# Transformer layer with convolution and gating mixers and routed expert MLPs

A Trainium2 kernel in Tile, and a series of changes to it. Each change is traced through the code, then its result is given.

The kernel mixes 512 tokens through convolution and spatial-gating branches, then routes each token to two of 32 experts. Experts are ranked by token count: `kr` is each expert's rank, `Pm` is the permutation from expert to rank, and the first NS ranks are experts whose weights load before the ranking is known. For each position in `order`, Pool gathers token rows by `gi`, PE runs `up` and `down`, and, except at the last NLATE positions, Pool scatters results into `yd` by `si`. SP streams expert weights in the order of `loads` into nine slots of the pool `m2`, handed out by `rot`, and Tile makes each new tile wait for the readers of the tile before it in its slot. Counts above a rank's capacity set `over`, for which `overflow()` processes the remaining tokens in up to NOV pieces.

## The inputs

The reference program's inputs, by name, type and shape:

~~~text
x: float32 [1, 512, 1024]
norm_mix_g: float32 [1, 1024]
w_in: float32 [1, 1024, 6144]
b_in: float32 [1, 6144]
conv_w: float32 [1, 31, 1024]
conv_b: float32 [1, 1024]
conv_ln_g: float32 [1, 1024]
conv_ln_b: float32 [1, 1024]
w_conv_out: float32 [1, 1024, 1024]
b_conv_out: float32 [1, 1024]
sg_ln_g: float32 [1, 1024]
sg_ln_b: float32 [1, 1024]
w_sg: float32 [1, 8, 128, 128]
b_sg: float32 [1, 8, 128]
w_sg_out: float32 [1, 1024, 1024]
b_sg_out: float32 [1, 1024]
w_out: float32 [1, 1024, 1024]
b_out: float32 [1, 1024]
norm_ffn_g: float32 [1, 1024]
w_router_group: float32 [1, 1024, 4]
b_router_group: float32 [1, 4]
w_router_expert: float32 [1, 1024, 32]
b_router_expert: float32 [1, 32]
w_expert_gate: float32 [1, 32, 1024, 512]
w_expert_up: float32 [1, 32, 1024, 512]
w_expert_down: float32 [1, 32, 512, 1024]
norm_final_g: float32 [1024]
~~~

## The kernel

This version passes the check below. Parts that the changes do not touch are left out, as marked.

~~~python
from contextlib import ExitStack
import numpy as np
import concourse.bass as bass
import concourse.tile as tile
from concourse import mybir
F32 = mybir.dt.float32
FR = mybir.dt.float32r
I32 = mybir.dt.int32
F16 = mybir.dt.float16
AF = mybir.ActivationFunctionType
ALU = mybir.AluOpType
AX = mybir.AxisListType
PSUM = bass.MemoryType.PSUM
DRAM = bass.MemoryType.DRAM
T, D, NB, KT, H, CW = 512, 1024, 4, 8, 8, 31
NE, NG, EPG, DE = 32, 4, 8, 512
NCH = 36
NS, NBIG, DEEP, NLATE, LATE_AT = 2, 8, 2, 3, -16
NOV, NMID = 14, 18
ORDER = "tsb" * 6 + "t" * 8 + "s" * 4
PJ = (2, 4, 6)
DJ = [j for j in range(8) if j not in PJ]
CN = 96 + CW * len(DJ) + 32 * len(PJ)
EPS = 1e-6
PAD = CW - 1
BIG = 1.0e30
(V_BA1, V_BA2, V_BU, V_BGB, V_BGA, V_BCO, V_BSO, V_CB, V_CG, V_CBB, V_SG, V_SB) = range(12)
R_GM, R_BV, R_GF, R_BO, R_GN, R_BS, R_BR = (0, 1024, 2048, 3072, 4096, 5120, 6144)
ROWS = 6144 + 36
def pack(x, norm_mix_g, w_in, b_in, conv_w, conv_b, conv_ln_g, conv_ln_b, w_conv_out, b_conv_out,
# ... lines 31 to 36 left out
    def proj(w):
        return w[0].reshape(KT, 128, 8, 128).transpose(2, 1, 0, 3)
    def chunk(t0, t1):
        return np.concatenate([t0, t1], axis=2).reshape(128, 2048)
    wco, wso = proj(a["w_conv_out"]), proj(a["w_sg_out"])
    ch = [chunk(win[0, j], win[1, j]) for j in range(8)]
    tok = lambda w: [w.reshape(KT, 128, D)[kh * 4:kh * 4 + 4, :, c * 512:c * 512 + 512].transpose(1, 0, 2).reshape(128, 2048)
                     for c in range(2) for kh in range(2)]
    ch += tok(a["w_in"][0][:, 3 * D:4 * D])
# ... lines 46 to 51 left out
    bi = a["b_in"][0].reshape(6, 8, 128)
    vec = lambda n: a[n][0].reshape(8, 128)
    vs = [bi[0], bi[1], bi[2], bi[5], bi[4], vec("b_conv_out"), vec("b_sg_out"), vec("conv_b"),
          vec("conv_ln_g"), vec("conv_ln_b"), vec("sg_ln_g"), vec("sg_ln_b")]
# ... lines 56 to 70 left out
def body(tc, nc, d, out, dbg=None):
    es = ExitStack()
    pe, act, dve, pool, sp = nc.tensor, nc.scalar, nc.vector, nc.gpsimd, nc.sync
    dbg = dbg or {}
    x, wmix, cst, rows, wsg, wexp = (d[k] for k in ("x", "wmix", "cst", "rows", "wsg", "wexp"))
    def mk(name, bufs=1, **k):
        return es.enter_context(tc.tile_pool(name=name, bufs=bufs, **k))
    keep = mk("keep")
    mp, mq = ExitStack(), ExitStack()
    big = mq.enter_context(tc.tile_pool(name="big", bufs=6))
    wsp = mq.enter_context(tc.tile_pool(name="wsp", bufs=3))
    stg = mq.enter_context(tc.tile_pool(name="stg", bufs=2))
    tmp = mp.enter_context(tc.tile_pool(name="tmp", bufs=2, side="right"))
    ddr = mk("ddr", space=DRAM)
    es.enter_context(tc.manual_schedule())
    h2d = ddr.tile([T, D], F32, name="h2d")
    yd = ddr.tile([2 * T, D], F32, name="yd")
    yo = ddr.tile([2 * T, D], F32, name="yo")
    ident = keep.tile([128, 128], F32, name="ident")
    cs = keep.tile([128, CN + KT * 36], F32, name="cs")
    eps = keep.tile([128, 1], F32, name="eps")
# ... lines 92 to 94 left out
    cpw = cs[:, CN - 32 * len(PJ):CN].rearrange("p (j q) -> p j q", q=32)
    def rowb(c0, n):
        return bass.AP(tensor=rows.tensor, offset=rows.offset + c0, ap=[[0, 128], [1, n]])
    def rsqrt(dst, v, tmp, scale=1.0):
        act.activation(dst, v, AF.Sqrt, bias=eps, scale=scale)
        newton(dst, v, tmp, scale)
    def newton(dst, v, tmp, scale):
        dve.tensor_scalar(tmp, v, scale, EPS, ALU.mult, ALU.add)
        dve.reciprocal(dst, dst)
        dve.scalar_tensor_tensor(tmp, dst, -0.5, tmp, ALU.mult, ALU.mult)
        dve.tensor_tensor(tmp, tmp, dst, ALU.mult)
        dve.scalar_tensor_tensor(dst, tmp, 1.5, dst, ALU.add, ALU.mult)
    ps = mk("ps", 6, space=PSUM)
    ps2 = mk("ps2", 2, space=PSUM)
    def acc():
        return ps.tile([128, 512], F32, name="acc", tag="acc")
    def aux():
        return ps2.tile([128, 512], F32, name="aux", tag="aux")
    F, HI, LO = {}, {}, {}
    def stage(i):
        if i < NCH:
            F[i] = stg.tile([128, 2048], F32, name=f"f{i}", tag="f")
            sp.dma_start(F[i], wmix[i])
    def split_into(i, src, np_, he=None):
        hl = wsp.tile([128, 2, 2048], FR, name=f"hl{i}", tag="hl")
# ... lines 120 to 132 left out
        if np_:
            pool.tensor_tensor(LO[i][:, n:], src[:, n:], h[:, n:], ALU.subtract)
    def split(i, np_=1024, he=None):
        if i < NCH:
            split_into(i, F[i], np_, he)
    def w3(i):
        r = lambda t: t.rearrange("p (k c) -> p k c", k=4 if 8 <= i < 12 or i >= 32 else KT)
        return r(HI[i]), r(LO[i])
    xs = big.tile([128, NB, D], F32, name="xs", tag="st")
    gr = tmp.tile([1, D], F32, name="gr", tag="wg", bufs=1)
# ... lines 143 to 151 left out
    vali = keep.tile([128, 8], F32, name="vali")
    slot = keep.tile([128, 128], F32, name="slot")
    i8 = keep.tile([128, NOV], F32, name="i8")
    for t_, pat, base, mul in ((vali, [[128, 8]], 1, 1), (slot, [[1, 128]], 0, 0), (i8, [[1, NOV]], 0, 0)):
        pool.iota(t_, pattern=pat, base=base, channel_multiplier=mul, allow_small_or_imprecise_dtypes=True)
    dve.tensor_scalar(ident, slot, 1.0, vali[:, 0:1], ALU.add, ALU.is_equal)
    desc = keep.tile([128, NE], F32, name="desc")
    pool.iota(desc, pattern=[[-1, NE]], base=NE, channel_multiplier=0, allow_small_or_imprecise_dtypes=True)
    dve.tensor_scalar(desc, desc, 1.0 / 64, None, ALU.mult)
    kre, kce, hf01 = (keep.tile([128, n], F32, name=q) for q, n in (("kre", NE), ("kce", 2), ("hf01", 1)))
    dve.tensor_copy(kre, desc)
    dve.tensor_scalar(kre[:, :NS], desc[:, :NS], 4096.0, None, ALU.add)
    dve.tensor_scalar(kce[:, 0:1], vali[:, 0:1], -1.0 / 64, (NE + 1) / 64.0, ALU.mult, ALU.add)
    dve.tensor_scalar(kce[:, 1:2], vali[:, 0:1], NS + 0.5, 4096.0, ALU.is_le, ALU.mult)
    dve.tensor_tensor(kce[:, 0:1], kce[:, 0:1], kce[:, 1:2], ALU.add)
    dve.tensor_scalar(hf01, vali[:, 0:1], 64.5, None, ALU.is_ge)
    ones = keep.tile([128, 128], F32, name="ones")
    pool.memset(ones, 1.0)
    capr = keep.tile([128, NE], F32, name="capr")
    pool.memset(capr[:, :NBIG], 128.0)
    pool.memset(capr[:, NBIG:NMID], 64.0)
    pool.memset(capr[:, NMID:], 32.0)
    qt4 = keep.tile([128, 1], F32, name="qt4")
    dve.tensor_scalar(qt4, vali[:, 0:1], 32.5, None, ALU.is_ge)
    for q in (64.5, 96.5):
        dve.scalar_tensor_tensor(qt4, vali[:, 0:1], q, qt4, ALU.is_ge, ALU.add)
    gp = [aux(), aux()]
    for hf in range(2):
        pe.matmul(gp[hf], ones[:1], gr[:, hf * 512:hf * 512 + 512], start=True, stop=True)
    sel = keep.tile([128, 32], F32, name="sel")
# ... lines 182 to 184 left out
    tri16 = keep.tile([128, 128], F16, name="tri16")
    ones16 = keep.tile([128, 128], F16, name="ones16")
    ecol = keep.tile([NE, 128], F16, name="ecol")
    dve.tensor_scalar(ecol, slot[:NE], 0.0, vali[:NE, 0:1], ALU.mult, ALU.add)
    dve.tensor_scalar(tri16, slot, 1.0, vali[:, 0:1], ALU.add, ALU.is_gt)
    pool.memset(ones16, 1.0)
    st = tmp.tile([128, 3 * NB + 1], F32, name="st1", tag="st1", bufs=1)
    act.activation(st[:, 3 * NB:], eps, AF.Sqrt)
    def pair(name, dt=FR):
        return [big.tile([128, KT, T], dt, name=f"{name}{q}", tag="st") for q in range(2)]
    hT = pair("hT")
    cA, cY = pair("cv", F32)
    def evac_hl(hi, lo, p):
        act.activation(hi, p, AF.Copy)
        dve.tensor_tensor(lo, p, hi.bitcast(F32), ALU.subtract)
    def head_a(b):
        sq = tmp.tile([128, D], F32, name="sq", tag="bv", bufs=1)
        act.activation(sq, xs[:, b], AF.Square, accum_out=st[:, b:b + 1])
        rsqrt(st[:, NB + b:NB + b + 1], st[:, b:b + 1], st[:, 2 * NB + b:2 * NB + b + 1], 1.0 / D)
    def head_s(b, hs=(0, 1)):
        for hf in hs:
            xx = xs[:, b, hf * 512:hf * 512 + 512]
            dve.scalar_tensor_tensor(xx, xx, st[:, NB + b:NB + b + 1], gp[hf], ALU.mult, ALU.mult)
# ... lines 208 to 222 left out
    head_s(1)
    head_b(0, lambda: split(0, 1024, ((act, 0, 640), (dve, 640, 1408), (pool, 1408, 2048))))
    head_b(1)
    head_a(2)
# ... lines 227 to 230 left out
    SC = {}
    brb = keep.tile([128, 36], F32, name="brb")
    gfp = keep.tile([128, 8], F32, name="gfp")
    def spatial_load():
# ... lines 235 to 237 left out
        SC["wg"] = tmp.tile([128, H, 128], F32, name="wg", tag="wg", bufs=1)
        sp.dma_start(SC["wg"], wsg.rearrange("p (h q) -> p h q", h=H))
        pool.memset(SC["wg"][64:128, :, 0:64], 0.0)
        SC["bv"] = tmp.tile([128, D], F32, name="bv", tag="bv", bufs=1)
        sp.dma_start(SC["bv"], rowb(R_BV, D))
        SC["TT"] = tmp.tile([128, H, 128], F32, name="TT", tag="TT", bufs=1)
# ... lines 244 to 253 left out
    def zero_rows(t, z):
        sp.dma_start(t.rearrange("(p r) (h c) -> p (r h) c", p=128, h=2), z.unsqueeze(1).to_broadcast([128, 16, DE]))
    bg, BI = [], [0]
    def run_bg(n):
        for _ in range(n):
            live = [q for q in bg if q]
            if not live:
                return
            i = BI[0] % min(len(live), 2)
            live[i].pop(0)()
            BI[0] += 1
    CT = {}
    def conv_load(j):
        ct = big.tile([128, 4096], F32, name=f"ct{j}", tag="st")
        xv = ct[:, :4 * 540].rearrange("p (g u) -> p g u", g=4)
        wv = ct[:, 4 * 540:4 * 540 + 1024].rearrange("p (q c) -> p q c", c=32)
        CT[j] = xv, wv
        pool.memset(xv[:, :, :32], 0.0)
        pool.tensor_tensor(wv, sel.unsqueeze(1).to_broadcast([128, 32, 32]),
                           cpw[:, PJ.index(j)].unsqueeze(2).to_broadcast([128, 32, 32]), ALU.mult)
    def conv_shift(j):
        xv = CT[j][0]
        for q in range(4):
            for g in range(4):
                sp.dma_start(xv[q * 32:q * 32 + 32, g, 28 + q:540], cA[g * 32:g * 32 + 32, j, :T - q])
# ... lines 279 to 287 left out
        def tap(s_):
            def f():
                t = PAD - s_
                if s_ == 0:
                    dve.tensor_scalar(cY[:, j], cA[:, j], cw(j, t), vec(V_CB, j), ALU.mult, ALU.add)
                else:
                    dve.scalar_tensor_tensor(cY[:, j, s_:], cA[:, j, :T - s_], cw(j, t), cY[:, j, s_:],
                                             ALU.mult, ALU.add)
            return f
        bg.append([tap(t) for t in range(CW)])
    def mm_feat(p, hi, lo, mv):
        n = 0
        for k in range(KT):
            for w, m in ((hi, 0), (hi, 1), (lo, 0)):
                pe.matmul(p, w[:, k], mv[m][:, k], start=n == 0, stop=n == 3 * KT - 1)
                n += 1
    def mm_tok(p, hi, lo, mv, b, kh):
        n = 0
        bs = slice(b * 128, (b + 1) * 128)
        for k in range(4):
            for w, m in ((hi, 0), (lo, 0), (hi, 1)):
                pe.matmul(p, mv[m][:, kh * 4 + k, bs], w[:, k], start=kh + n == 0, stop=kh == 1 and n == 11)
                n += 1
    def pre(i):
        split(i + 2, 1024 if i < 1 else 0)
        stage(i + 4)
    def unit_a(i):
# ... lines 315 to 318 left out
            def part(b, n, w, m):
                bs = slice(b * 256, (b + 1) * 256)
                for p, c in ((p1, 0), (p2, 128)):
                    for k in range(KT):
                        pe.matmul(p[:, bs], w[:, k, c:c + 128], hT[m][:, k, bs], start=n + k == 0,
                                  stop=n == 2 and k == KT - 1)
# ... lines 325 to 342 left out
        sg = tmp.tile([128, T], F32, name="sg", tag="sg")
# ... lines 344 to 350 left out
        if i == 3:
            z = tmp.tile([128, DE], F32, name="z", tag="s1")
# ... lines 353 to 356 left out
    V = keep.tile([128, NB, D], F32, name="V", tag="X")
    vst = tmp.tile([128, NB, 2, 6], F32, name="vst", tag="vst", bufs=1)
    vmv = tmp.tile([128, NB, 2], F32, name="vmv", tag="vmv", bufs=1)
    vrs = tmp.tile([128, 2, NB], F32, name="vrs", tag="vrs", bufs=1)
    VP = {}
# ... lines 362 to 386 left out
    def evac_s(hl, j, s):
        act.activation(hl[0][:, j], s, AF.Copy)
        dve.tensor_tensor(hl[1][:, j], s, hl[0][:, j].bitcast(F32), ALU.subtract)
    S = {}
    UU = {}
    def unit_u(i):
# ... lines 393 to 396 left out
        for q in range(2):
# ... lines 398 to 402 left out
            u = tmp.tile([128, T], F32, name="u", tag="sg")
# ... lines 404 to 406 left out
    def unit_s(i):
        for q in range(2):
# ... lines 409 to 413 left out
            s1 = tmp.tile([128, NB, 128], F32, name="s1", tag="s1")
# ... lines 415 to 420 left out
    SG = {}
    def unit_g(i, vb):
        hi, lo = w3(i)
        pre(i)
        for q in range(2):
# ... lines 426 to 431 left out
            SG[j] = tmp.tile([128, T], F32, name="sgt", tag="sgt")
            act.activation(SG[j], p, AF.Sigmoid, bias=vec(vb, j))
    def unit_yb(i):
# ... lines 435 to 438 left out
        if i == 17:
            S["mB"] = keep.tile([128, KT, T], F32, name="mB", tag="X")
# ... lines 441 to 446 left out
    def unit_ya(i):
        hi, lo = w3(i)
        pre(i)
        if i == 25:
            S["m"] = [[t[:, q] for q in range(2)] for t in
                      (big.tile([128, 2, KT, T // 2], FR, name=f"mT{g}", tag="st") for g in range(2))]
        for q in range(2):
# ... lines 454 to 456 left out
            m = tmp.tile([128, T], F32, name="m", tag="s1")
# ... lines 458 to 461 left out
    def colsum(src):
# ... lines 463 to 466 left out
        q = tmp.tile([128, T], F32, name="cs", tag="s1")
        act.activation(q, p, AF.Copy, scale=1.0 / 32)
        return q
    def colsum2(q):
        p = aux()
        pe.matmul(p, ones, q, start=True, stop=True)
        return p
    def conv_ln_mean():
        run_bg(1000)
        S["q"] = colsum(cY)
    def conv_ln_d():
        p = colsum2(S["q"])
        for k in range(KT):
            dve.scalar_tensor_tensor(cY[:, k], p, -1.0 / D, cY[:, k], ALU.mult, ALU.add)
            act.activation(cA[:, k], cY[:, k], AF.Square)
    def conv_ln_var():
        S["q"] = colsum(cA)
    def conv_ln_z():
        p = colsum2(S["q"])
        r = tmp.tile([128, 2, T], F32, name="crs", tag="bv", bufs=1)
        rsqrt(r[:, 0], p, r[:, 1], 1.0 / D)
        for k in range(KT):
            dve.tensor_tensor(cY[:, k], cY[:, k], r[:, 0], ALU.mult)
            act.activation(cY[:, k], cY[:, k], AF.Silu, bias=vec(V_CBB, k), scale=vec(V_CG, k))
    def conv_ln_out():
        S["y"] = pair("yT")
        for k in range(KT):
            evac_s(S["y"], k, cY[:, k])
# ... lines 495 to 513 left out
    def dump(name, t):
        if name in dbg:
            sp.dma_start(dbg[name], t)
    mp.close()
    m1 = es.enter_context(tc.tile_pool(name="m1", bufs=1, side="right", reuse_waits="tile"))
    X2 = keep.tile([128, NB, D], F32, name="X2", tag="X")
    rbo = m1.tile([128, D], F32, name="rbo", tag="rbo")
# ... lines 521 to 527 left out
    scr = m1.tile([128, D], F32, name="scr", tag="rbo")
    cused = [0]
    def kt_(shape, name, dt=F32):
        n = int(np.prod(shape)) * (1 if dt == F16 else 2)
        c = cused[0]
        if c + n > 2 * CN:
            return keep.tile([128] + shape, dt, name=name)
        cused[0] += n
        v = cs[:, c // 2:(c + n) // 2]
        v = v if dt == F32 else v.bitcast(dt)
        names = "abcd"[:len(shape)]
        return v.rearrange(f"p ({' '.join(names)}) -> p {' '.join(names)}", **dict(zip(names, shape)))
    def bc(t, n):
        return t.unsqueeze(len(t.shape)).to_broadcast(list(t.shape) + [n])
    ss, sr, LG = kt_([NB, 2], "ss"), kt_([3, NB], "sr"), kt_([NB, 36], "LG")
    gmx, V8, rk = kt_([NB], "gmx"), kt_([NB, 8], "V8"), kt_([8], "rk")
    A = kt_([2, NB, NE], "A", F16)
# ... lines 545 to 562 left out
    def out_tr(c, b):
        p = aux()
        for k in range(4):
            pe.transpose(p[:, k * 128:(k + 1) * 128], X2[:, b, (4 * c + k) * 128:(4 * c + k + 1) * 128], ident)
        xTs[c, b] = xT = m1.tile([128, 512], F32, name="x2T", tag=("xh", "xl")[(b + c) % 2])
        act.activation(xT, p, AF.Copy)
    def out_logits(c, b):
        xT = xTs[c, b]
        for k in range(4):
            pe.matmul(lgp[:, b * 36:b * 36 + 36], xT[:, k * 128:(k + 1) * 128], wr[:, 4 * c + k],
                      start=(c, b, k) == (0, 0, 0), stop=c == 1 and k == 3, skip_group_check=True)
    def scratch(b):
        o = 512 * (b % 2)
        t = [scr[:, o + q * NE:o + q * NE + NE] for q in range(4)]
        ov = scr[:, o + 128:o + 128 + NE].bitcast(F16).rearrange("p (j e) -> p j e", j=2)
        oh = scr[:, o + 256:o + 384].bitcast(F16).rearrange("p (j e) -> p j e", j=2)
        return t, ov, oh
    def route_norm(b):
        bs = slice(b, b + 1)
        dve.tensor_reduce(sr[:, 0, bs], ss[:, b], AX.X, ALU.add)
        rsqrt(sr[:, 1, bs], sr[:, 0, bs], sr[:, 2, bs], 1.0 / D)
    def route_sel(b):
        bs = slice(b, b + 1)
        t, ov, oh = scratch(b)
        lg = LG[:, b]
# ... lines 588 to 590 left out
        k4, km = t[0][:, :NG], t[0][:, 8:9]
        dve.scalar_tensor_tensor(k4, gl, gmx[:, bs], desc[:, :NG], ALU.is_equal, ALU.mult)
        dve.tensor_reduce(km, k4, AX.X, ALU.max)
        dve.tensor_scalar(k4, k4, km, 1.0, ALU.is_equal, ALU.subtract)
        dve.scalar_tensor_tensor(t[1].rearrange("p (g e) -> p g e", g=NG), bc(k4, EPG), BIG, el, ALU.mult, ALU.add)
        v8 = V8[:, b]
        dve.max(v8, t[1])
        dve.scalar_tensor_tensor(t[2], t[1], v8[:, 0:1], desc, ALU.is_ge, ALU.add)
        dve.scalar_tensor_tensor(t[2], t[1], v8[:, 1:2], t[2], ALU.is_ge, ALU.mult)
        w8 = t[0][:, 16:24]
# ... lines 601 to 604 left out
        if b + 1 < NB:
            dve.tensor_tensor(P16[:, b + 1], P16[:, b], S16[:, b], ALU.add)
        vb = vali.rearrange("p (j b) -> p j b", j=2)[:, :, b]
        dve.tensor_tensor(ov, A[:, :, b], bc(vb, NE), ALU.mult)
    def route_rank(b):
# ... lines 610 to 619 left out
    def route_tab(b):
        t, ov, oh = scratch(b)
        for j in range(2):
            pe.matmul(tab[:, :NS], oh[:, j], ov[:, j, :NS], start=b + j == 0, stop=b + j == NB, skip_group_check=True)
            pe.matmul(tabT, ov[:, j], oh[:, j], start=False, stop=b + j == NB, skip_group_check=True)
    def h2_out(b):
        h2[b] = m1.tile([128, D], F32, name=f"h2{b}", tag="ysb", bufs=2)
        act.activation(h2[b], X2[:, b], AF.Copy, scale=sr[:, 1, b:b + 1])
        pool.dma_start(h2d[b * 128:(b + 1) * 128], h2[b])
    steps = [(0, kh, b) for kh in range(2) for b in range(NB)] + [(1, kh, b) for b in range(NB) for kh in range(2)]
    split(34, 1024)
    for n, (c, kh, b) in enumerate(steps):
        out_mm(c, kh, b)
        if n == NB - 1:
            split(35, 1024)
        done = lambda lag, cs_: n >= lag and steps[n - lag][1] and steps[n - lag][0] in cs_
        for lag, f in ((1, out_tr), (2, out_logits)):
            if done(lag, (0, 1)):
                f(steps[n - lag][0], steps[n - lag][2])
        for lag, f in ((1, route_norm), (2, h2_out), (2, route_sel), (4, route_rank), (5, route_tab)):
            if done(lag, (1,)):
                f(steps[n - lag][2])
    mq.close()
    m2 = es.enter_context(tc.tile_pool(name="m2", bufs=1, reuse_waits="tile"))
    cap = [128] * NS + [min(128 if r < NBIG else 64 if r < NMID else 32, 2 * T // (r - NS + 1)) for r in range(NS, NE)]
    order, left = list(range(NS)), {"b": list(range(NS, NBIG)), "s": list(range(NBIG, NMID)), "t": list(range(NMID, NE))}
    for c in ORDER:
        order.append(left[c].pop(0))
    rows_ = lambda r: 128 if r < NBIG else 64 if r < NMID else 32
    loads = [(0, 0), (0, 1), (1, 0), (1, 1), (0, 2), (1, 2), (2, 0), (2, 1)]
    for n in range(3, NE):
        loads += [(n, 0), (n, 1), (n - 1, 2)]
    loads = loads[:-3] + [(NE - 2, 2), ("Y", 0), ("Y", 1)] + [(NE - 1, q) for q in range(3)]
    loads.insert(LATE_AT, ("late", 0))
    SLOTS = (1, 3, 4, 5, 8, 0, 6, 7, 2)
    NSLOT = len(SLOTS)
    W, EV, nld = {}, {}, [0]
    rot, tag_of = [SLOTS[k] for k in (0, 1, 2, 3, 4, 6, 7, 5, 8)], {}
    def wtile(k, t=None):
        if t is None:
            t = rot.pop(0)
            if k >= len(loads) or loads[k][0] != "late":
                rot.append(t)
        tag_of[k] = f"w{t}"
        return m2.tile([128, 4096], F32, name=f"w{k}", tag=f"w{t}")
    lay = sorted(range(NSLOT), key=lambda k: SLOTS[k])
    W0 = {k: wtile(k, SLOTS[k]) for k in lay if SLOTS[k] < 7}
    XG = [m2.tile([128, D], F32, name=f"xg{q}", tag=f"xg{q}") for q in range(2)]
    pads = [m2.tile([128, DE], F32, name=f"pad{q}", tag=q) for q in ("sg", "h")]
    for q in ("hh", "hl"):
        m2.tile([128, DE], F32, name=f"room{q}", tag=q)
    W0.update({k: wtile(k, SLOTS[k]) for k in lay if SLOTS[k] >= 7})
    inflight, scattered = [], []
    after = mybir.DependencyInfo(mybir.DependencyClass.Sync, mybir.DependencyReason.DATA)
    def throttle(ins):
        inflight.append(ins)
        if len(inflight) > DEEP:
            tc.add_manual_dep(ins.ins, inflight[-1 - DEEP].ins.name, after, reason="loads in turn")
    def piece():
        k = nld[0]
        if k >= len(loads) or (loads[k][0] == "Y" and not scattered):
            return
        nld[0] += 1
        n, q = loads[k]
        W[n, q] = W0.pop(k) if k in W0 else wtile(k)
        if n == "late":
            late()
            return
        if n == "Y":
            Y = W[n, q].rearrange("p (b c) -> p b c", b=NB)
            sp.dma_start(Y, yd[q * T:q * T + T].rearrange("(b p) c -> p b c", p=128))
            return
        r = order[n]
        if r < NS:
            throttle(sp.dma_start(W[n, q], wexp[r, q]))
            return
# ... lines 696 to 698 left out
        parts = {(NE - 1, 0): 2, (NE - 1, 1): 4, (NE - 1, 2): 4}.get((n, q), 1)
        v = lambda t: t.rearrange("p (h k) -> p h k", h=1 if q == 2 else 2)
        step = 4096 // parts // (1 if q == 2 else 2)
        for z in range(parts):
            zs = slice(z * step, (z + 1) * step)
            src = wexp[bass.ds(EV[r], 1), q].rearrange("o p (h k) -> p (o h) k", h=1 if q == 2 else 2)
            ins = sp.dma_start(v(W[n, q])[:, :, zs], src[:, :, zs])
            if z == 0:
                throttle(ins)
    for _ in range(3 * NS):
        piece()
    out_tr(1, NB - 1)
# ... lines 711 to 716 left out
    for q in range(2):
        pool.memset(XG[q], 0.0)
    route_sel(NB - 1)
    route_rank(NB - 1)
    route_tab(NB - 1)
    fill = [0, 0]
    def sm(shape):
        n = int(np.prod(shape))
        q = 0 if fill[0] + n <= DE else 1
        v = pads[q][:, fill[q]:fill[q] + n]
        fill[q] += n
        if len(shape) > 1:
            names = "abcd"[:len(shape)]
            v = v.rearrange(f"p ({' '.join(names)}) -> p {' '.join(names)}", **dict(zip(names, shape)))
        return v
    def slots(p, n, gi_, si_):
        tb = sm([3, n])
        dve.tensor_scalar(tb[:, 0], p, 0.0, 8192.0, ALU.is_equal, ALU.mult)
        dve.scalar_tensor_tensor(tb[:, 1], p, -1.0, tb[:, 0], ALU.add, ALU.add)
        dve.tensor_scalar(tb[:, 2], tb[:, 1], float(T), -float(T), ALU.is_ge, ALU.mult)
        dve.tensor_tensor(gi_, tb[:, 1], tb[:, 2], ALU.add)
        if si_ is not None:
            dve.tensor_copy(si_, tb[:, 1])
        return tb[:, 1]
    gi, si = kt_([NE], "gi", I32), kt_([NE], "si", I32)
    eid = kt_([NE], "eid", I32)
    def gather(n):
        if n >= NE:
            return
        r = order[n]
        m = cap[r]
        pool.indirect_dma_start(out=XG[n % len(XG)][:m], out_offset=None, in_=h2d,
                                in_offset=bass.IndirectOffsetOnAxis(ap=gi[:m, r:r + 1], axis=0),
                                bounds_check=T - 1, oob_is_err=False)
    slots(tab[:, :NS], NS, gi[:, :NS], si[:, :NS])
    gather(0)
    gather(1)
    pc = acc()
    pe.matmul(pc[:, :NE], ones16, P16[:, NB - 1], start=True, stop=False)
    pe.matmul(pc[:, :NE], ones16, S16[:, NB - 1], start=False, stop=True)
    pe.matmul(pc[:NE, 64:65], P16[:, NB - 1], ones16[:, :1], start=False, stop=False, skip_group_check=True)
    pe.matmul(pc[:NE, 64:65], S16[:, NB - 1], ones16[:, :1], start=False, stop=True, skip_group_check=True)
    krow, kcol, kr, cnt = sm([NE]), sm([1]), kt_([1], "kr"), sm([1])
    dve.tensor_tensor(krow, pc[:, :NE], kre, ALU.add)
    dve.tensor_tensor(kcol[:NE], pc[:NE, 64:65], kce[:NE, 0:1], ALU.add)
    kg = sm([NE])
    dve.scalar_tensor_tensor(kg[:NE], krow[:NE], kcol[:NE], ones[:NE, :NE], ALU.is_gt, ALU.mult, accum_out=kr[:NE])
    Pm = sm([NE // 2]).bitcast(F16)[:NE]
    dve.tensor_scalar(Pm, slot[:NE, :NE], kr[:NE], None, ALU.is_equal)
    pq = acc()
    pe.matmul(pq[:, :NE], ecol, Pm, start=True, stop=True)
    dve.tensor_scalar(eid, pq[:, :NE], -1.0, None, ALU.add)
    tT = sm([3, 64]).rearrange("p a b -> p (a b)").bitcast(F16).rearrange("p (q s) -> p q s", q=3)[:NE]
    act.activation(tT[:, 0], tabT, AF.Copy)
    for q in (2, 4):
        dve.tensor_copy(tT[:, q // 2].rearrange("p (a b) -> p a b", a=q),
                        tabT[:, :128 // q].unsqueeze(1).to_broadcast([NE, q, 128 // q]))
    pt = acc()
    pe.matmul(pt[:, :NBIG], tT[:, 0], Pm[:, :NBIG], start=True, stop=True)
    pe.matmul(pt[:, NBIG:NMID], tT[:, 1], Pm[:, NBIG:NMID], start=True, stop=True)
    pe.matmul(pt[:, NMID:NE], tT[:, 2], Pm[:, NMID:], start=True, stop=True)
    cc = sm([64]).bitcast(F16)[:NE]
    tb1 = slots(pt[:, NS:NE], NE - NS, gi[:, NS:], None)
    dve.tensor_copy(si[:, NS:NBIG], tb1[:, :NBIG - NS])
    dve.tensor_scalar(si[:, NBIG:NMID], tb1[:, NBIG - NS:NMID - NS], 2.0, hf01, ALU.mult, ALU.add)
    dve.tensor_scalar(si[:, NMID:], tb1[:, NMID - NS:], 4.0, qt4, ALU.mult, ALU.add)
    XG += [m1.tile([128, D], F32, name=f"xg{2 + q}", tag=t) for q, t in enumerate(("gfb", "rbo"))]
    for q in (2, 3):
        pool.memset(XG[q], 0.0)
        gather(q)
    E, XT = {}, {}
    def x_tr(n):
        if n >= NE:
            return
        m = rows_(order[n])
        xg = XG[n % len(XG)]
        XT[n] = xT = m1.tile([128, KT, m], F32, name="xT", tag=("xh", "xl")[n % 2])
        nb = max(1, m * KT // 512)
        kb = KT // nb
        for hf in range(nb):
# ... lines 797 to 799 left out
                pe.transpose(p[:, k * m:(k + 1) * m], xg[:m, kk * 128:(kk + 1) * 128], ident[:m, :m])
            pv = p[:, :kb * m].rearrange("p (k t) -> p k t", k=kb)
            ks = slice(hf * kb, hf * kb + kb)
            dve.tensor_tensor(xT[:, ks], pv, bc(gfp[:, ks], m), ALU.mult)
        gather(n + len(XG))
    def up(n, c):
        small, tiny = order[n] >= NBIG, order[n] >= NMID
        if c == 0:
            E[n] = {}
            p = E[n]["p"] = acc()
            E[n]["g"], E[n]["u"] = (p[64:128, :256 if tiny else DE], p[:64, :256 if tiny else DE]) if small else (p, acc())
        w = W[n, c].rearrange("p (q k f) -> p q k f", q=2, k=4)
        for kk in range(4):
            kt = c * 4 + kk
            if tiny:
                for i in range(4):
                    f = i % 2 * 256
                    pe.matmul(E[n]["p"][i * 32:i * 32 + 32, :256], XT[n][:, kt], w[:, 1 - i // 2, kk, f:f + 256],
                              start=kt == 0, stop=kt == KT - 1, skip_group_check=True)
                continue
            for q in range(2):
                pe.matmul(E[n]["gu"[q]], XT[n][:, kt], w[:, q, kk], start=kt == 0, stop=kt == KT - 1,
                          skip_group_check=True)
    def glu(n):
        m = max(64, rows_(order[n]))
        fw = 256 if order[n] >= NMID else DE
        s_ = m2.tile([128, DE], F32, name="sg", tag="sg")[:m, :fw]
        act.activation(s_, E[n]["g"], AF.Silu)
        E[n]["h"] = h = m2.tile([128, DE], F32, name="h", tag="h")[:m, :fw]
# ... lines 829 to 832 left out
    def h_tr(n):
        m = max(64, rows_(order[n]))
        nk = 2 if order[n] >= NMID else 4
        p = acc()
        for k in range(nk):
            pe.transpose(p[:, k * m:(k + 1) * m], E[n]["h"][:, k * 128:(k + 1) * 128], ident[:m, :m])
        hh = m2.tile([128, nk, m], F32, name="hh", tag="hh")
# ... lines 840 to 842 left out
    def down_mm(n, y, first=True):
        w = W[n, 2].rearrange("p (k f) -> p k f", k=4)
        for kt in range(4):
            for hf in range(2):
                pe.matmul(y[hf], E[n]["hT"][:, kt], w[:, kt, hf * 512:hf * 512 + 512], start=first and kt == 0,
                          stop=kt == 3, skip_group_check=True)
    ydq = yd.rearrange("t (h c) -> (t h) c", h=4)
    def down_tiny(n):
        r = order[n]
        w = W[n, 2].rearrange("p (k f) -> p k f", k=4)
        p = acc()
        for kt in range(4):
            f = kt // 2 * 32
            for i in range(4):
                pe.matmul(p[i * 32:i * 32 + 32, :256], E[n]["hT"][:, kt % 2, f:f + 32], w[:, kt, i * 256:i * 256 + 256],
                          start=kt == 0, stop=kt == 3, skip_group_check=True)
        ysb = m1.tile([128, 256], F32, name="ysb", tag="ysb", bufs=2)
        act.activation(ysb, p[:, :256], AF.Copy)
        pool.indirect_dma_start(out=ydq, out_offset=bass.IndirectOffsetOnAxis(ap=si[:, r:r + 1], axis=0),
                                in_=ysb, in_offset=None, bounds_check=8 * T - 1, oob_is_err=False)
    def down(n):
        small = order[n] >= NBIG
        if order[n] >= NMID:
            down_tiny(n)
            return
        p = acc()
        y = [p[:64], p[64:]] if small else [p, acc()]
        if n >= NE - NLATE:
            late_down(n, y)
            return
        down_mm(n, y)
        ysb = m1.tile([128, 512 if small else D], F32, name="ysb", tag="ysb", bufs=2)
        if small:
            act.activation(ysb, p, AF.Copy)
        else:
            act.activation(ysb[:, :512], y[0], AF.Copy)
            dve.tensor_copy(ysb[:, 512:], y[1])
        r = order[n]
        m = 64 + cap[r] if small else cap[r]
        pool.indirect_dma_start(out=ydh if small else yd,
                                out_offset=bass.IndirectOffsetOnAxis(ap=si[:m, r:r + 1], axis=0),
                                in_=ysb[:m], in_offset=None, bounds_check=(4 if small else 2) * T - 1, oob_is_err=False)
    wt, fs = kt_([4, NB], "wt"), kt_([3, NB], "fs")
    ge, gs = kt_([NB, NG], "ge"), kt_([NB], "gs")
    LT = {"ws": kt_([1], "ws")}
    f1, same = kt_([3], "f1"), m2.tile([128, 128], F32, name="same", tag="hl")
    sv, so = kt_([2, 2], "sv"), kt_([1], "so", I32)
    mx, over = kt_([1], "mx"), kt_([1], "over", I32)
    def route_rest():
        for q in range(NLATE):
            r, h = order[NE - NLATE + q] - NS, (slice(0, 64), slice(64, 128), slice(0, 128))[q]
            dve.tensor_copy(sv[h, q // 2, 0:1], tb1[h, r:r + 1])
        dve.tensor_scalar(sv[:, :, 1], sv[:, :, 0], -float(T), None, ALU.add)
        dve.tensor_scalar(so, gi[:, order[-1]:order[-1] + 1], 2.0, hf01, ALU.mult, ALU.add)
        dve.tensor_copy(cnt[:NE], pc[:NE, 64:65])
        dve.tensor_scalar(cc, slot[:NE], 0.0, cnt[:NE], ALU.mult, ALU.add)
        pe.matmul(pq[:, NE:2 * NE], cc, Pm, start=True, stop=True)
        dve.tensor_tensor(krow, pq[:, NE:2 * NE], capr, ALU.subtract)
        dve.tensor_reduce(mx, krow, AX.X, ALU.max)
        dve.tensor_scalar(over, mx, 0.0, None, ALU.is_gt)
        dve.tensor_tensor(ge, LG[:, :, :NG], bc(gmx, NG), ALU.subtract)
        act.activation(ge, ge, AF.Exp)
        dve.tensor_reduce(gs, ge, AX.X, ALU.add)
        dve.reciprocal(gs, gs)
        dve.tensor_tensor(wt[:, 0], V8[:, :, 1], V8[:, :, 0], ALU.subtract)
        act.activation(wt[:, 0], wt[:, 0], AF.Exp)
        dve.tensor_scalar(wt[:, 1], wt[:, 0], 1.0, None, ALU.add)
        dve.reciprocal(wt[:, 1], wt[:, 1])
        dve.tensor_tensor(wt[:, 2], wt[:, 1], gs, ALU.mult)
        dve.tensor_tensor(wt[:, 3], wt[:, 2], wt[:, 0], ALU.mult)
        dve.tensor_tensor(same.rearrange("p (q s) -> p q s", q=2), ident[:, :64].unsqueeze(1).to_broadcast([128, 2, 64]),
                          ident[:, 64:].unsqueeze(1).to_broadcast([128, 2, 64]), ALU.add)
    def late():
# ... lines 916 to 921 left out
        LT["o1"], LT["ot"] = LT["wr"][:, 1], LT["wr"][:, 0, :256].rearrange("p (b s) -> p b s", b=NB)
        pool.iota(LT["io"], pattern=[[1, T]], base=0, channel_multiplier=0, allow_small_or_imprecise_dtypes=True)
    def late_rows(j):
        p = aux()
        for b in range(NB):
            dg = LT["tm"][:, b * 128:b * 128 + 128]
            dve.tensor_scalar(dg, ident, wt[:, 2 + j, b:b + 1], None, ALU.mult)
            pe.matmul(p[:, b * 128:b * 128 + 128], ones, dg, start=True, stop=True)
        act.activation(LT["wr"][:, j], p, AF.Copy)
# ... lines 931 to 945 left out
    def late_down(n, y):
        if n == NE - NLATE:
            LT["c"] = m1.tile([128, 2, DE], F32, name="yc", tag="ysb", bufs=2)
        else:
            y = y[::-1]
        down_mm(n, y)
        h = slice(0, 64) if n == NE - NLATE else slice(64, 128)
        act.activation(LT["c"][h, 0], y[0], AF.Copy)
        act.activation(LT["c"][h, 1], y[1], AF.Copy)
    def late_add(ohs, ys, b):
        for hf in range(2):
            p = acc()
            pe.matmul(p, ohs[hf][:, b * 128:b * 128 + 128], ys[hf], start=True, stop=True)
            xx = X2[:, b, hf * 512:hf * 512 + 512]
            dve.tensor_tensor(xx, xx, p, ALU.add)
    def y_add(Y, j, bs=range(NB)):
        for b in bs:
            yv = Y[j].rearrange("p (b c) -> p b c", b=NB)[:, b]
            dve.scalar_tensor_tensor(X2[:, b], yv, wt[:, 2 + j, b:b + 1], X2[:, b], ALU.mult, ALU.add)
    def finish_a(O, bs=range(NB)):
        for b in bs:
            act.activation(O[:, b], X2[:, b], AF.Square, accum_out=fs[:, 0, b:b + 1])
    def finish_b(O, bs):
        for b in bs:
            dve.scalar_tensor_tensor(O[:, b], X2[:, b], fs[:, 1, b:b + 1], LT["gnb"], ALU.mult, ALU.mult)
            sp.dma_start(out[b * 128:(b + 1) * 128], O[:, b])
# ... lines 972 to 993 left out
    Y = [W["Y", j] for j in range(2)]
    O = wtile(nld[0]).rearrange("p (b c) -> p b c", b=NB)
# ... lines 996 to 1001 left out
    act.activation(f1[:, 0:1], eps, AF.Sqrt)
    pool.tensor_tensor(X2[:, 3], X2[:, 3], y3, ALU.add)
    for b in (0, 1, 3, 2):
        if b < 3:
# ... lines 1006 to 1013 left out
    def late_x(b):
        for hf in range(2):
            pe.matmul(y[hf], LT["ot"][:, b], X2[:, b, hf * 512:hf * 512 + 512], start=b == 0, stop=False,
                      skip_group_check=True)
# ... lines 1018 to 1028 left out
    o31 = m1.tile([128, DE], F32, name="o31", tag="ysb", bufs=2)
# ... lines 1030 to 1033 left out
    dve.scalar_tensor_tensor(o31, p, f1[:, 1:2], LT["tm"], ALU.mult, ALU.mult)
    pool.indirect_dma_start(out=out.rearrange("t (h c) -> (t h) c", h=2),
                            out_offset=bass.IndirectOffsetOnAxis(ap=so, axis=0), in_=o31, in_offset=None,
                            bounds_check=2 * T - 1, oob_is_err=False)
    def overflow():
        p = acc()
        down_mm(NE - 1, [p[:64], p[64:]])
        y1 = m1.tile([128, DE], F32, name="y1", tag="ysb", bufs=2)
        dve.tensor_copy(y1, p)
        for b in range(NB):
            late_add([LT["o1"][:64], LT["o1"][64:]], [y1[:64], y1[64:]], b)
        kept = [tag_of[loads.index(q)] for q in (("late", 0), (NE - 1, 2))]
        free = [f"w{t}" for t in SLOTS if f"w{t}" not in kept]
        z = m2.tile([128, DE], F32, name="z", tag=free[0])
        pool.memset(z, 0.0)
        zero_rows(yo, z)
        fill[:] = [0, 0]
        pads[:] = [m2.tile([128, DE], F32, name=f"opad{q}", tag=q) for q in ("sg", "h")]
# ... lines 1052 to 1054 left out
        n16 = m2.tile([128, 2, 128], F16, name="n16", tag="hl")
        nv = n16[:NE, 0]
        ce, cd, ov = sm([1])[:NE], sm([NE // 2]).bitcast(F16)[:NE], sm([128])[:NE]
        dve.tensor_scalar(ce, kr[:NE], NBIG - 0.5, 64.0, ALU.is_lt, ALU.mult)
        t1 = sm([1])[:NE]
        dve.tensor_scalar(t1, kr[:NE], NMID - 0.5, 32.0, ALU.is_lt, ALU.mult)
        dve.tensor_tensor(ce, ce, t1, ALU.add)
        dve.tensor_scalar(ce, ce, 32.0, None, ALU.add)
        dve.tensor_scalar(cd, ident[:NE, :NE], ce, None, ALU.mult)
        dve.tensor_scalar(ov, pn[:NE, :128], ce, None, ALU.subtract)
        dve.tensor_scalar(nv, ov, 0.0, None, ALU.is_gt)
        for c in (128.0, 256.0, 384.0):
            dve.scalar_tensor_tensor(nv, ov, c, nv, ALU.is_gt, ALU.add)
        pb = acc()
# ... lines 1069 to 1075 left out
        pa = m1.tile([128, NOV, NE], F32, name="pa", tag="xh")
# ... lines 1077 to 1089 left out
        oh2 = m1.tile([128, 8, 128], F16, name="oh2", tag="xl")
        dve.tensor_tensor(oh2, slot.unsqueeze(1).to_broadcast([128, 8, 128]), bc(rm, 128), ALU.is_equal)
        ov2 = n16[:, 1, :8 * NOV].rearrange("p (q i) -> p q i", q=8)
        o2 = sm([8, NOV])
        dve.tensor_tensor(o2, i8.unsqueeze(1).to_broadcast([128, 8, NOV]), bc(ob, NOV), ALU.is_equal)
        dve.tensor_tensor(ov2, o2, bc(vali, NOV), ALU.mult)
        p2 = acc()
        for q in range(8):
            pe.matmul(p2[:, :NOV], oh2[:, q], ov2[:, q], start=q == 0, stop=q == 7)
        gi2, si2 = kt_([NOV], "gi2", I32), kt_([NOV], "si2", I32)
        slots(p2[:, :NOV], NOV, gi2, si2)
        ei = sm([NOV])
        dve.tensor_tensor(pa, base[:, 1:].unsqueeze(1).to_broadcast([128, NOV, NE]), bc(i8, NE), ALU.is_le)
        dve.tensor_reduce(ei, pa, AX.X, ALU.add)
        dve.tensor_scalar(ei, ei, float(NE - 1), None, ALU.min)
        wi, wf, p1 = kt_([3, NOV], "wi", I32), sm([NOV]), sm([1])
        dve.tensor_scalar(p1, vali[:, 0:1], -1.0, None, ALU.add)
        for q in range(3):
            dve.tensor_scalar(wf, ei, 384.0, 128.0 * q, ALU.mult, ALU.add)
            dve.tensor_scalar(wi[:, q], wf, p1, None, ALU.add)
        wrows = wexp.rearrange("e q p c -> (e q p) c")
        NR = NE * 384
        def wload(t, q, i):
            pool.indirect_dma_start(out=t, out_offset=None, in_=wrows,
                                    in_offset=bass.IndirectOffsetOnAxis(ap=wi[:, q, i:i + 1], axis=0),
                                    bounds_check=NR - 1, oob_is_err=False)
        for i in range(NOV):
            wp = [m2.tile([128, 4096], F32, name=f"wo{q}", tag=free[3 * (i % 2) + q]) for q in range(3)]
            for q in range(3):
                wload(wp[q], q, i)
            xg = XG[i % 2]
            pool.indirect_dma_start(out=xg, out_offset=None, in_=h2d,
                                    in_offset=bass.IndirectOffsetOnAxis(ap=gi2[:, i:i + 1], axis=0),
                                    bounds_check=T - 1, oob_is_err=False)
            xT = m1.tile([128, KT, 128], F32, name="xTo", tag="xh")
            for hf in range(2):
                p = aux()
                for k in range(4):
                    kk = hf * 4 + k
                    pe.transpose(p[:, k * 128:(k + 1) * 128], xg[:, kk * 128:(kk + 1) * 128], ident)
                ks = slice(hf * 4, hf * 4 + 4)
                dve.tensor_tensor(xT[:, ks], p.rearrange("p (k t) -> p k t", k=4), bc(gfp[:, ks], 128), ALU.mult)
            pg = [acc(), acc()]
# ... lines 1133 to 1136 left out
            h = m2.tile([128, DE], F32, name="ho", tag="h")
# ... lines 1138 to 1142 left out
            hT_ = m2.tile([128, 4, 128], F32, name="hTo", tag="hl")
            dve.tensor_copy(hT_.rearrange("p k t -> p (k t)"), p)
            ysb = m1.tile([128, D], F32, name="yso", tag="ysb", bufs=2)
# ... lines 1146 to 1153 left out
        Yo = [m2.tile([128, 4096], F32, name=f"yo{j}", tag=free[j]) for j in range(2)]
        Oo = m2.tile([128, 4096], F32, name="oo", tag=free[2]).rearrange("p (b c) -> p b c", b=NB)
        gno = m2.tile([128, D], F32, name="gno", tag=free[3])
# ... lines 1157 to 1169 left out
def build(tc, nc, d, o, **k):
    body(tc, nc, d, o["out"], dbg=o)
def kernel(**inputs):
# ... lines 1173 to 1176 left out
    d = {k: nc.dram_tensor(f"in_{k}", v.shape, mybir.dt.from_np(v.dtype), kind="ExternalInput").ap()
         for k, v in arrays.items()}
    out = nc.dram_tensor("out", [T, D], F32, kind="ExternalOutput").ap()
# ... lines 1180 to 1184 left out
~~~

## The check

Each version is built for the chip and then run in the instruction-level simulator with its race detector on. The run must end, and the outputs must be finite and agree with the reference within bounds. A version can fail by a data race (a PSUM bank conflict among them), a semaphore race, a deadlock, NaN or inf, wrong values, a read of memory that it has not written, or a refusal by the build. The simulator fills memory that was never written with NaN and refuses most reads of bytes that still belong to an earlier tile. Tile gives a tile its slot at its first write; tiles of one tag take their slots in the order in which the code first writes them, while other ready work may be reordered; a deadlock over slots is found when the kernel is built.

## Change 1, to the kernel above

~~~diff
--- before.py
+++ after.py
@@ -160,15 +160,16 @@
     dve.tensor_scalar(desc, desc, 1.0 / 64, None, ALU.mult)
     kre, kce, hf01 = (keep.tile([128, n], F32, name=q) for q, n in (("kre", NE), ("kce", 2), ("hf01", 1)))
     dve.tensor_copy(kre, desc)
-    dve.tensor_scalar(kre[:, :NS], desc[:, :NS], 4096.0, None, ALU.add)
+    dve.tensor_scalar(kre[:, :NS], desc[:, :NS], 65536.0, None, ALU.mult)
     dve.tensor_scalar(kce[:, 0:1], vali[:, 0:1], -1.0 / 64, (NE + 1) / 64.0, ALU.mult, ALU.add)
-    dve.tensor_scalar(kce[:, 1:2], vali[:, 0:1], NS + 0.5, 4096.0, ALU.is_le, ALU.mult)
-    dve.tensor_tensor(kce[:, 0:1], kce[:, 0:1], kce[:, 1:2], ALU.add)
+    dve.tensor_scalar(kce[:, 1:2], vali[:, 0:1], NS + 0.5, 65535.0, ALU.is_le, ALU.mult)
+    dve.scalar_tensor_tensor(kce[:, 0:1], kce[:, 0:1], kce[:, 1:2], kce[:, 0:1], ALU.mult, ALU.add)
     dve.tensor_scalar(hf01, vali[:, 0:1], 64.5, None, ALU.is_ge)
     ones = keep.tile([128, 128], F32, name="ones")
     pool.memset(ones, 1.0)
     capr = keep.tile([128, NE], F32, name="capr")
-    pool.memset(capr[:, :NBIG], 128.0)
+    pool.memset(capr[:, :NS], 64.0)
+    pool.memset(capr[:, NS:NBIG], 128.0)
     pool.memset(capr[:, NBIG:NMID], 64.0)
     pool.memset(capr[:, NMID:], 32.0)
     qt4 = keep.tile([128, 1], F32, name="qt4")
~~~

The change builds the rank keys of the first NS experts in kre and kce by a large multiple of their descending index instead of a constant offset, and sets capr to 64 for those ranks. Two things are to be checked: whether krow and kcol hold exactly equal keys for each expert, and whether overflow() leaves out right when capr sends it a count that ce still admits.

`desc` holds (32 - e)/64, so `kre` becomes (32 - e) * 1024 for the first two experts: 32768 and 31744. On partition e, `kce[:, 0:1]` starts at the same (32 - e)/64, and `kce[:, 1:2]` is 65535 for e below 2 and 0 elsewhere. For e = 1 the product 31 * 65535 / 64 = 31743.515625 needs 21 bits, so fp32 holds it, and adding 31/64 gives 31744. For e = 0, 32767.5 + 0.5 gives 32768. Counts are integers up to 512, so both sums are exact and `ALU.is_gt` never counts an expert above itself. Ranks 0 and 1 are experts 0 and 1.

`capr` is subtracted in `route_rest`, so a static count of 65 to 128 now sets `over`. In `overflow()`, `ce` is 64 + 32 + 32 = 128 for that rank, `ov` is not positive and `nv` is 0. The main path already gathers and scatters `cap[r]` = 128 rows. An empty entry of `p2` becomes 8191 in `slots`, so `gi2` is 7679, above T - 1, and `si2` lies beyond the 1024 rows of `yo`, which `zero_rows` cleared. Nothing is lost or added twice.

Verdict: it passes the check.

Result: the version passed the check.

## Change 2, to the kernel above

~~~diff
--- before.py
+++ after.py
@@ -729,12 +729,12 @@
             names = "abcd"[:len(shape)]
             v = v.rearrange(f"p ({' '.join(names)}) -> p {' '.join(names)}", **dict(zip(names, shape)))
         return v
-    def slots(p, n, gi_, si_):
+    def slots(p, n, gi_, si_, o=0):
         tb = sm([3, n])
         dve.tensor_scalar(tb[:, 0], p, 0.0, 8192.0, ALU.is_equal, ALU.mult)
         dve.scalar_tensor_tensor(tb[:, 1], p, -1.0, tb[:, 0], ALU.add, ALU.add)
         dve.tensor_scalar(tb[:, 2], tb[:, 1], float(T), -float(T), ALU.is_ge, ALU.mult)
-        dve.tensor_tensor(gi_, tb[:, 1], tb[:, 2], ALU.add)
+        dve.tensor_tensor(gi_, tb[:, 1, o:], tb[:, 2, o:], ALU.add)
         if si_ is not None:
             dve.tensor_copy(si_, tb[:, 1])
         return tb[:, 1]
@@ -748,7 +748,7 @@
         pool.indirect_dma_start(out=XG[n % len(XG)][:m], out_offset=None, in_=h2d,
                                 in_offset=bass.IndirectOffsetOnAxis(ap=gi[:m, r:r + 1], axis=0),
                                 bounds_check=T - 1, oob_is_err=False)
-    slots(tab[:, :NS], NS, gi[:, :NS], si[:, :NS])
+    slots(tab[:, :NS], NS, gi[:, :NS], None)
     gather(0)
     gather(1)
     pc = acc()
@@ -772,7 +772,8 @@
         dve.tensor_copy(tT[:, q // 2].rearrange("p (a b) -> p a b", a=q),
                         tabT[:, :128 // q].unsqueeze(1).to_broadcast([NE, q, 128 // q]))
     pt = acc()
-    pe.matmul(pt[:, :NBIG], tT[:, 0], Pm[:, :NBIG], start=True, stop=True)
+    pe.matmul(pt[:, NS:NBIG], tT[:, 0], Pm[:, NS:NBIG], start=True, stop=True)
+    pe.matmul(pt[:, :NS], tT[:, 1], Pm[:, :NS], start=True, stop=True)
     pe.matmul(pt[:, NBIG:NMID], tT[:, 1], Pm[:, NBIG:NMID], start=True, stop=True)
     pe.matmul(pt[:, NMID:NE], tT[:, 2], Pm[:, NMID:], start=True, stop=True)
     cc = sm([64]).bitcast(F16)[:NE]
~~~

The change gives slots an offset argument, stops passing si for the first NS columns, and splits the first pt matmul so that columns below NS use tT[:, 1]. Two things are to be checked: whether every column of si that down reads has been written with scatter rows, and whether the start=True matmul into pt[:, :NS] leaves the other columns of pt intact.

`kt_` hands out `cs` up to 2 * CN = 694 half-words. `ss`, `sr`, `LG`, `gmx`, `V8`, `rk` and `A` use 16 + 24 + 288 + 8 + 64 + 16 + 256 = 672, and `si` needs 64, so `si` is a fresh `keep.tile`. Its columns 0 and 1 were written by `slots(tab[:, :NS], NS, gi[:, :NS], si[:, :NS])`, whose last argument is now `None`. The three writes after `tb1` start at `si[:, NS:NBIG]` and cover columns 2 to 31.

`order` begins 0, 1, so `down(0)` has r = 0, is neither small nor late, and issues its scatter with `ap=si[:m, r:r + 1]` and m = 128. That reads column 0 of `si`, which was never written. A chip would use leftover bytes as row numbers and lose or misplace expert 0's outputs.

The start=True matmul into `pt[:, :NS]` shares a bank with columns 2 to 7. The Trainium skill (PSUM — Partial Sum Buffer) states that such a matmul clears written-bits, not data, over the bank. Each column range is one complete matmul, so `tb1` reads intact values.

Verdict: it reads memory that it has not written, or goes out of bounds.

Result: the version read memory that it had not written, or went out of bounds.

~~~text
RuntimeError: Attempt to read data for sbuf tensor si_3260 (id: 207) accessed memory that's uninitialized
~~~

## Change 3, on top of change 1

~~~diff
--- before.py
+++ after.py
@@ -15,9 +15,9 @@
 T, D, NB, KT, H, CW = 512, 1024, 4, 8, 8, 31
 NE, NG, EPG, DE = 32, 4, 8, 512
 NCH = 36
-NS, NBIG, DEEP, NLATE, LATE_AT = 2, 8, 2, 3, -16
-NOV, NMID = 14, 18
-ORDER = "tsb" * 6 + "t" * 8 + "s" * 4
+NS, NBIG, DEEP, NLATE, LATE_AT = 3, 8, 2, 3, -16
+NOV, NMID = 15, 18
+ORDER = "tsb" * 5 + "t" * 9 + "s" * 5
 PJ = (2, 4, 6)
 DJ = [j for j in range(8) if j not in PJ]
 CN = 96 + CW * len(DJ) + 32 * len(PJ)
@@ -642,20 +642,20 @@
                 f(steps[n - lag][2])
     mq.close()
     m2 = es.enter_context(tc.tile_pool(name="m2", bufs=1, reuse_waits="tile"))
-    cap = [128] * NS + [min(128 if r < NBIG else 64 if r < NMID else 32, 2 * T // (r - NS + 1)) for r in range(NS, NE)]
+    cap = [64] * NS + [min(128 if r < NBIG else 64 if r < NMID else 32, 2 * T // (r - NS + 1)) for r in range(NS, NE)]
     order, left = list(range(NS)), {"b": list(range(NS, NBIG)), "s": list(range(NBIG, NMID)), "t": list(range(NMID, NE))}
     for c in ORDER:
         order.append(left[c].pop(0))
-    rows_ = lambda r: 128 if r < NBIG else 64 if r < NMID else 32
-    loads = [(0, 0), (0, 1), (1, 0), (1, 1), (0, 2), (1, 2), (2, 0), (2, 1)]
-    for n in range(3, NE):
+    rows_ = lambda r: 64 if r < NS else 128 if r < NBIG else 64 if r < NMID else 32
+    loads = [(0, 0), (0, 1), (1, 0), (1, 1), (0, 2), (2, 0), (2, 1), (1, 2), (2, 2), (3, 0), (3, 1)]
+    for n in range(4, NE):
         loads += [(n, 0), (n, 1), (n - 1, 2)]
     loads = loads[:-3] + [(NE - 2, 2), ("Y", 0), ("Y", 1)] + [(NE - 1, q) for q in range(3)]
     loads.insert(LATE_AT, ("late", 0))
     SLOTS = (1, 3, 4, 5, 8, 0, 6, 7, 2)
     NSLOT = len(SLOTS)
     W, EV, nld = {}, {}, [0]
-    rot, tag_of = [SLOTS[k] for k in (0, 1, 2, 3, 4, 6, 7, 5, 8)], {}
+    rot, tag_of = list(SLOTS), {}
     def wtile(k, t=None):
         if t is None:
             t = rot.pop(0)
@@ -730,12 +730,12 @@
             names = "abcd"[:len(shape)]
             v = v.rearrange(f"p ({' '.join(names)}) -> p {' '.join(names)}", **dict(zip(names, shape)))
         return v
-    def slots(p, n, gi_, si_):
+    def slots(p, n, gi_, si_, o=0):
         tb = sm([3, n])
         dve.tensor_scalar(tb[:, 0], p, 0.0, 8192.0, ALU.is_equal, ALU.mult)
         dve.scalar_tensor_tensor(tb[:, 1], p, -1.0, tb[:, 0], ALU.add, ALU.add)
         dve.tensor_scalar(tb[:, 2], tb[:, 1], float(T), -float(T), ALU.is_ge, ALU.mult)
-        dve.tensor_tensor(gi_, tb[:, 1], tb[:, 2], ALU.add)
+        dve.tensor_tensor(gi_, tb[:, 1, o:], tb[:, 2, o:], ALU.add)
         if si_ is not None:
             dve.tensor_copy(si_, tb[:, 1])
         return tb[:, 1]
@@ -749,7 +749,7 @@
         pool.indirect_dma_start(out=XG[n % len(XG)][:m], out_offset=None, in_=h2d,
                                 in_offset=bass.IndirectOffsetOnAxis(ap=gi[:m, r:r + 1], axis=0),
                                 bounds_check=T - 1, oob_is_err=False)
-    slots(tab[:, :NS], NS, gi[:, :NS], si[:, :NS])
+    slots(tab[:, :NS], NS, gi[:, :NS], None)
     gather(0)
     gather(1)
     pc = acc()
@@ -773,14 +773,15 @@
         dve.tensor_copy(tT[:, q // 2].rearrange("p (a b) -> p a b", a=q),
                         tabT[:, :128 // q].unsqueeze(1).to_broadcast([NE, q, 128 // q]))
     pt = acc()
-    pe.matmul(pt[:, :NBIG], tT[:, 0], Pm[:, :NBIG], start=True, stop=True)
+    pe.matmul(pt[:, NS:NBIG], tT[:, 0], Pm[:, NS:NBIG], start=True, stop=True)
+    pe.matmul(pt[:, :NS], tT[:, 1], Pm[:, :NS], start=True, stop=True)
     pe.matmul(pt[:, NBIG:NMID], tT[:, 1], Pm[:, NBIG:NMID], start=True, stop=True)
     pe.matmul(pt[:, NMID:NE], tT[:, 2], Pm[:, NMID:], start=True, stop=True)
     cc = sm([64]).bitcast(F16)[:NE]
-    tb1 = slots(pt[:, NS:NE], NE - NS, gi[:, NS:], None)
-    dve.tensor_copy(si[:, NS:NBIG], tb1[:, :NBIG - NS])
-    dve.tensor_scalar(si[:, NBIG:NMID], tb1[:, NBIG - NS:NMID - NS], 2.0, hf01, ALU.mult, ALU.add)
-    dve.tensor_scalar(si[:, NMID:], tb1[:, NMID - NS:], 4.0, qt4, ALU.mult, ALU.add)
+    tb1 = slots(pt[:, :NE], NE, gi[:, NS:], None, NS)
+    dve.tensor_copy(si[:, NS:NBIG], tb1[:, NS:NBIG])
+    for c0, c1, mul, off in ((0, NS, 2.0, hf01), (NBIG, NMID, 2.0, hf01), (NMID, NE, 4.0, qt4)):
+        dve.tensor_scalar(si[:, c0:c1], tb1[:, c0:c1], mul, off, ALU.mult, ALU.add)
     XG += [m1.tile([128, D], F32, name=f"xg{2 + q}", tag=t) for q, t in enumerate(("gfb", "rbo"))]
     for q in (2, 3):
         pool.memset(XG[q], 0.0)
@@ -804,7 +805,7 @@
             dve.tensor_tensor(xT[:, ks], pv, bc(gfp[:, ks], m), ALU.mult)
         gather(n + len(XG))
     def up(n, c):
-        small, tiny = order[n] >= NBIG, order[n] >= NMID
+        small, tiny = rows_(order[n]) < 128, order[n] >= NMID
         if c == 0:
             E[n] = {}
             p = E[n]["p"] = acc()
@@ -862,7 +863,7 @@
         pool.indirect_dma_start(out=ydq, out_offset=bass.IndirectOffsetOnAxis(ap=si[:, r:r + 1], axis=0),
                                 in_=ysb, in_offset=None, bounds_check=8 * T - 1, oob_is_err=False)
     def down(n):
-        small = order[n] >= NBIG
+        small = rows_(order[n]) < 128
         if order[n] >= NMID:
             down_tiny(n)
             return
@@ -891,7 +892,7 @@
     mx, over = kt_([1], "mx"), kt_([1], "over", I32)
     def route_rest():
         for q in range(NLATE):
-            r, h = order[NE - NLATE + q] - NS, (slice(0, 64), slice(64, 128), slice(0, 128))[q]
+            r, h = order[NE - NLATE + q], (slice(0, 64), slice(64, 128), slice(0, 128))[q]
             dve.tensor_copy(sv[h, q // 2, 0:1], tb1[h, r:r + 1])
         dve.tensor_scalar(sv[:, :, 1], sv[:, :, 0], -float(T), None, ALU.add)
         dve.tensor_scalar(so, gi[:, order[-1]:order[-1] + 1], 2.0, hf01, ALU.mult, ALU.add)
@@ -1060,6 +1061,8 @@
         t1 = sm([1])[:NE]
         dve.tensor_scalar(t1, kr[:NE], NMID - 0.5, 32.0, ALU.is_lt, ALU.mult)
         dve.tensor_tensor(ce, ce, t1, ALU.add)
+        dve.tensor_scalar(t1, kr[:NE], NS - 0.5, -64.0, ALU.is_lt, ALU.mult)
+        dve.tensor_tensor(ce, ce, t1, ALU.add)
         dve.tensor_scalar(ce, ce, 32.0, None, ALU.add)
         dve.tensor_scalar(cd, ident[:NE, :NE], ce, None, ALU.mult)
         dve.tensor_scalar(ov, pn[:NE, :128], ce, None, ALU.subtract)
~~~

The change raises NS to 3 and NOV to 15, runs the static experts with 64 rows on the split-half path, and reorders ORDER, loads and rot. Two things are to be checked: whether gi, si and wexp[r] name the same expert and tokens for every r below NS, and whether each tile from rot takes a slot whose earlier reads do not depend on the new load.

`wexp[r, q]` and `tab[:, :NS]` are indexed by expert, so weights and `gi` belong to expert r. Column r of `pt` goes through `Pm`, by rank. The keys of experts 0 to 2 start at 32768, 31744 and 30720 and counts reach at most 512, so rank r is expert r. `tT[:, 1]` repeats `tabT[:, :64]`, so partitions s and 64 + s of `si` name the same row t of `yd`, as 2t and 2t + 1 through `hf01`. `gather` fetches 64 rows, and `down` puts output columns 0 to 511 in `p[:64]` and the rest in `p[64:]`, matching those half rows.

The first 3 * NS = 9 entries of `loads` are exactly the static pieces and take `SLOTS` in order. From then on load k replaces load k - 9. `late`, at index 82, keeps slot 3, and loads from 91 on replace k - 8. The replaced tile is read by `up(n, c)`, which needs that load, or by `down_mm(n)` or `down_tiny(n)`, which needs (n, 0), (n, 1) and (n, 2). All stand at or before the replaced load, so no reader needs the new one.

Verdict: it passes the check.

Result: the version passed the check.

## Change 4, on top of change 3

~~~diff
--- before.py
+++ after.py
@@ -655,9 +655,11 @@
     SLOTS = (1, 3, 4, 5, 8, 0, 6, 7, 2)
     NSLOT = len(SLOTS)
     W, EV, nld = {}, {}, [0]
-    rot, tag_of = list(SLOTS), {}
+    rot, tag_of = list(SLOTS[:-1]), {}
     def wtile(k, t=None):
         if t is None:
+            if k == NSLOT + 10:
+                rot.insert(0, SLOTS[-1])
             t = rot.pop(0)
             if k >= len(loads) or loads[k][0] != "late":
                 rot.append(t)
~~~

The change leaves the last entry of SLOTS out of rot and puts it at the front when wtile is called with k equal to NSLOT + 10. Two things are to be checked: whether loads 17 and 18 take slots whose earlier tiles are fully read without waiting on those loads, and whether late, Y, O and overflow() still get slots that hold no live tile.

Loads 9 to 16 take slots 1, 3, 4, 5, 8, 0, 6, 7. Load 17, (6, 0), then takes slot 1 from load 9, (3, 0), and load 18, (6, 1), takes slot 3 from load 10, (3, 1). The readers are the matmuls of `up(3, 0)` and `up(3, 1)`, which need `XT[3]` and loads 9 and 10. `throttle` ties loads 17 and 18 to loads 15 and 16, also earlier. At k = 19 slot 2 enters at the front and serves (5, 2) after `down_mm(2)` has read load 8, which needs loads 5, 6 and 8. No wait points forward.

From load 20 the nine slots cycle as 4, 5, 8, 0, 6, 7, 1, 3, 2. `late` at index 82 gets slot 2 after (23, 2) and is not appended. The remaining eight rotate: Y takes slots 0 and 6 after (27, 2) and (29, 0), load 98, (31, 2), takes slot 3, and `O` takes slot 4 after (30, 1). `overflow()` derives `kept` from `tag_of`, giving w2 and w3, and leaves seven tags in `free`. The lines shown index up to `free[5]`, and the kept tags are not in `free`, so its own `down_mm(NE - 1, ...)` and `LT["o1"]` keep their tiles.

Verdict: it passes the check.

Result: the version passed the check.

## Change 5, on top of change 3

~~~diff
--- before.py
+++ after.py
@@ -160,10 +160,10 @@
     dve.tensor_scalar(desc, desc, 1.0 / 64, None, ALU.mult)
     kre, kce, hf01 = (keep.tile([128, n], F32, name=q) for q, n in (("kre", NE), ("kce", 2), ("hf01", 1)))
     dve.tensor_copy(kre, desc)
-    dve.tensor_scalar(kre[:, :NS], desc[:, :NS], 65536.0, None, ALU.mult)
+    dve.tensor_scalar(kre[:, :NS], desc[:, :NS], 4096.0, None, ALU.add)
     dve.tensor_scalar(kce[:, 0:1], vali[:, 0:1], -1.0 / 64, (NE + 1) / 64.0, ALU.mult, ALU.add)
-    dve.tensor_scalar(kce[:, 1:2], vali[:, 0:1], NS + 0.5, 65535.0, ALU.is_le, ALU.mult)
-    dve.scalar_tensor_tensor(kce[:, 0:1], kce[:, 0:1], kce[:, 1:2], kce[:, 0:1], ALU.mult, ALU.add)
+    dve.tensor_scalar(kce[:, 1:2], vali[:, 0:1], NS + 0.5, 4096.0, ALU.is_le, ALU.mult)
+    dve.tensor_tensor(kce[:, 0:1], kce[:, 0:1], kce[:, 1:2], ALU.add)
     dve.tensor_scalar(hf01, vali[:, 0:1], 64.5, None, ALU.is_ge)
     ones = keep.tile([128, 128], F32, name="ones")
     pool.memset(ones, 1.0)
@@ -749,7 +749,7 @@
         pool.indirect_dma_start(out=XG[n % len(XG)][:m], out_offset=None, in_=h2d,
                                 in_offset=bass.IndirectOffsetOnAxis(ap=gi[:m, r:r + 1], axis=0),
                                 bounds_check=T - 1, oob_is_err=False)
-    slots(tab[:, :NS], NS, gi[:, :NS], None)
+    slots(tab[:, :NS], NS, gi[:, :NS], si[:, :NS])
     gather(0)
     gather(1)
     pc = acc()
@@ -773,8 +773,7 @@
         dve.tensor_copy(tT[:, q // 2].rearrange("p (a b) -> p a b", a=q),
                         tabT[:, :128 // q].unsqueeze(1).to_broadcast([NE, q, 128 // q]))
     pt = acc()
-    pe.matmul(pt[:, NS:NBIG], tT[:, 0], Pm[:, NS:NBIG], start=True, stop=True)
-    pe.matmul(pt[:, :NS], tT[:, 1], Pm[:, :NS], start=True, stop=True)
+    pe.matmul(pt[:, :NBIG], tT[:, 0], Pm[:, :NBIG], start=True, stop=True)
     pe.matmul(pt[:, NBIG:NMID], tT[:, 1], Pm[:, NBIG:NMID], start=True, stop=True)
     pe.matmul(pt[:, NMID:NE], tT[:, 2], Pm[:, NMID:], start=True, stop=True)
     cc = sm([64]).bitcast(F16)[:NE]
~~~

The change restores the additive 4096 keys in kre and kce, writes si[:, :NS] from tab in slots, and computes pt[:, :NBIG] from tT[:, 0] in one matmul. Two things are to be checked: whether column r of pt belongs to expert r for every r below NS, and whether partitions 64 to 127 of si[:, :NS] name the same tokens as partitions 0 to 63.

The key of expert e below NS = 3 is now 4096 + count + (32 - e)/64. The index term spans 2/64 among the three, so one token of difference decides, and column r of `Pm[:, :NS]` selects the one of the three with the r-th largest count, counted from 0. `gi[:, :NS]` still comes from `tab[:, :NS]` by expert, and `piece` loads `wexp[r, q]`. Wherever the counts of experts 0 to 2 do not already descend, `si` sends the outputs of at least two of them to another expert's tokens.

`pt[:, :NBIG]` is built from `tT[:, 0]`, the undivided `tabT`, so partition 64 + s of a static column holds slot 64 + s. The loop entry `(0, NS, 2.0, hf01)` overwrites what `slots` put in `si[:, :NS]` with twice these values plus `hf01`. `down` scatters 128 partitions, and `p[64:]` holds columns 512 to 1023 of slot s. With an empty slot 64 + s the index is 2 * 8191 + 1 = 16383, above 4 * T - 1, and the half row is dropped. With a filled one it lands on another token. This fault needs no particular order of the counts, so static tokens end with wrong sums in the output.

Verdict: it gives wrong values.

Result: the version gave wrong values.

~~~text
output 0 (1, 512, 1024): relative error 2.306e-01 (under 2e-2 is asked for); farthest at (0, 478, 238): -23.52317237854004 for 25.46084976196289
~~~
